# A change to a kernel

A Trainium2 kernel in Tile. Each change is traced through the code before it is run; then its result is given, and at the end why.

## The inputs

From the reference program:

~~~python
D_MODEL = 1024
BATCH = 1
SEQ = 1024
DEPTH = 1
DEC_BATCH = 1
DEC_SEQ = 256
PAST_LEN = 128
D_CONV = D_MODEL
CONV_WIDTH = 3
D_MLSTM = D_MODEL
N_MLSTM_HEADS = 4
HEAD_DIM = D_MLSTM // N_MLSTM_HEADS
CHUNK = 128
N_GATE_SLOTS = 4
D_IN = 4 * D_CONV + 5 * D_MLSTM + N_GATE_SLOTS * N_MLSTM_HEADS + 2 * D_MODEL
EPS = 1e-6
NEG_BIG = -1e30
kernel_name = "hybrid_conv_mlstm_bidir_encoder"
_drawn_inputs = setup_inputs
def setup_inputs(seed: int = 0) -> dict:
    key = jax.random.key(seed)
    ks = jax.random.split(key, 20)
    f32 = jnp.float32
    D = D_MODEL
    nrm = lambda k, shape, s: jax.random.normal(k, shape, f32) * s
    forget_base = 3.0 + jnp.linspace(0.0, 3.0, N_MLSTM_HEADS, dtype=f32)
    b_gates = jnp.stack([
        nrm(ks[0], (DEPTH, N_MLSTM_HEADS), 0.1),
        forget_base + nrm(ks[1], (DEPTH, N_MLSTM_HEADS), 0.1),
        nrm(ks[2], (DEPTH, N_MLSTM_HEADS), 0.1),
        forget_base + nrm(ks[3], (DEPTH, N_MLSTM_HEADS), 0.1),
    ], axis=1)
    return {
        "x_prompt": nrm(ks[4], (BATCH, SEQ, D), 1.0),
        "x_sample": nrm(ks[5], (DEC_BATCH, DEC_SEQ, D), 1.0),
        "c_prompt": nrm(ks[6], (BATCH, D), 1.0),
        "c_sample": nrm(ks[7], (DEC_BATCH, D), 1.0),
        "w_ada": nrm(ks[8], (DEPTH, D, 3 * D), 0.1 * D ** -0.5),
        "b_ada": nrm(ks[9], (DEPTH, 3 * D), 0.02),
        "norm_g": 1.0 + nrm(ks[10], (DEPTH, D), 0.02),
        "w_in": nrm(ks[11], (DEPTH, D, D_IN), D ** -0.5),
        "b_gates": b_gates,
        "conv_w": nrm(ks[12], (DEPTH, CONV_WIDTH, D_CONV), CONV_WIDTH ** -0.5),
        "conv_b": nrm(ks[13], (DEPTH, D_CONV), 0.02),
        "mh_norm_g": 1.0 + nrm(ks[14], (DEPTH, D_MLSTM), 0.02),
        "w_proj_conv": nrm(ks[15], (DEPTH, D_CONV, D), D_CONV ** -0.5),
        "w_proj_mlstm": nrm(ks[16], (DEPTH, D_MLSTM, D), D_MLSTM ** -0.5),
        "w_out": nrm(ks[17], (DEPTH, D, D), D ** -0.5),
        "final_norm_g": 1.0 + nrm(ks[18], (D,), 0.02),
    }
def setup_inputs(seed=0):
    import zlib
    import numpy as np
    out = dict(_drawn_inputs(seed))
    spreads = {}
    factors = {'b_ada': 6.929,
     'norm_g': 8.0,
     'b_gates': 4.101,
     'conv_b': 172.109,
     'mh_norm_g': 200.0,
     'w_proj_mlstm': 3.117,
     'final_norm_g': 22.149}
    for name, (base, spread) in spreads.items():
        noise = np.random.default_rng([zlib.crc32(name.encode()), seed]).standard_normal(out[name].shape)
        drawn = base * np.exp(spread * noise) if base else spread * noise
        out[name] = jnp.asarray(drawn.astype(out[name].dtype))
    for name, factor in factors.items():
        out[name] = (out[name] * factor).astype(out[name].dtype)
    return out
~~~

## The kernel

This version passes the check below. Parts that the changes do not touch are left out, as marked.

~~~python
from contextlib import ExitStack
from itertools import chain
import concourse.bass as bass
import concourse.tile as tile
from concourse import mybir
from concourse.masks import make_identity
from concourse._compat import with_exitstack
F32 = mybir.dt.float32
F32R = mybir.dt.float32r
AF = mybir.ActivationFunctionType
ALU = mybir.AluOpType
DRAM = bass.MemoryType.DRAM
PSUM = bass.MemoryType.PSUM
P = 128
D = 1024
KT = D // P
T0, T1 = 1024, 256
T = T0 + T1
NH = 4
HD = 256
NC = T // P
EPS = 1e-6
NEG = -1e30
QC_F32 = False
OBS = [(0, 384), (384, 256), (640, 384), (1024, 256)]
HBS = [(0, T // 2), (T // 2, T // 2)]
TH2 = T // 2
TQ = T // 4
SEQS = [(0, 8), (8, 2)]
CB, CC, CX, CZ, CQ, CK, CV, CO, CMZ, CGP, CGM = (
    0, 1024, 2048, 3072, 4096, 5120, 6144, 7168, 8192, 9216, 9232)
def fp(ap):
    return ap.bitcast(F32)
@with_exitstack
def encoder_kernel(
    ctx: ExitStack,
# ... lines 37 to 40 left out
):
    nc = tc.nc
    V, A, G, PE = nc.vector, nc.scalar, nc.gpsimd, nc.tensor
    dma = nc.sync.dma_start
    def x_rows(c):
        return x_prompt[0, c * P:(c + 1) * P, :] if c < 8 else x_sample[0, (c - 8) * P:(c - 7) * P, :]
    def y_rows(c):
        return y_prompt[0, c * P:(c + 1) * P, :] if c < 8 else y_sample[0, (c - 8) * P:(c - 7) * P, :]
    win = w_in[0].rearrange("(k p) n -> p k n", p=P)
    wada = w_ada[0].rearrange("(k p) n -> p k n", p=P)
# ... lines 51 to 53 left out
    const = ctx.enter_context(tc.tile_pool(name="const", bufs=1))
    dram = ctx.enter_context(tc.tile_pool(name="dram", bufs=1, space=DRAM))
    pstack = ctx.enter_context(ExitStack())
    misc = [pstack.enter_context(tc.tile_pool(name="psA", bufs=2, space=PSUM))]
    def misc_tile():
        return misc[0].tile([P, 512], F32, tag="misc", name="misc")
    a_dr = dram.tile([P, P], F32, name="a_dr")
    zc_dr = dram.tile([D, T], F32, name="zc_dr")
    gb_dr = dram.tile([2, D], F32, name="gb_dr")
    yc_dr = dram.tile([D, T], F32, name="yc_dr")
    ym_dr = dram.tile([D, T], F32, name="ym_dr")
    og_dr = dram.tile([D, T], F32, name="og_dr")
    th_dr = dram.tile([2 * D, T], F32, name="th_dr")
    h12_dr = dram.tile([D // 2, TH2], F32, name="h12_dr")
    ident = const.tile([P, P], F32, name="ident")
    make_identity(nc, ident[:])
    masks = const.tile([P, 2, P], F32, name="masks")
    G.memset(masks[:], 0.0)
    G.affine_select(out=masks[:, 0, :], in_=masks[:, 0, :], pattern=[[-1, P]], compare_op=ALU.is_ge,
                    fill=NEG, base=0, channel_multiplier=1)
    G.affine_select(out=masks[:, 1, :], in_=masks[:, 1, :], pattern=[[1, P]], compare_op=ALU.is_ge,
                    fill=NEG, base=0, channel_multiplier=-1)
    ones = const.tile([P, P], F32, name="ones")
    G.memset(ones[:], 1.0)
    zero = const.tile([P, 1], F32, name="zero")
    V.memset(zero[:], 0.0)
    RC, RNG, RMH, RCW, RCB, RSH, NR = 0, 16, 24, 32, 56, 64, 80
    r0stack = ctx.enter_context(ExitStack())
    rows = r0stack.enter_context(tc.tile_pool(name="rows", bufs=1, side="right")).tile([P, P], F32, name="rows")
    dma(rows[0:8, :], c_prompt.rearrange("a (r p) -> (a r) p", p=P))
    dma(rows[8:16, :], c_sample.rearrange("a (r p) -> (a r) p", p=P))
    dma(rows[RSH:RSH + 16, :], b_ada[0, 0:2 * D].rearrange("(r p) -> r p", p=P))
    dma(rows[RNG:RNG + 8, :], norm_g.rearrange("a (r p) -> (a r) p", p=P))
    dma(rows[RMH:RMH + 8, :], mh_norm_g.rearrange("a (r p) -> (a r) p", p=P))
    dma(rows[RCW:RCW + 24, :], conv_w.rearrange("a w (r p) -> (a w r) p", p=P))
    dma(rows[RCB:RCB + 8, :], conv_b.rearrange("a (r p) -> (a r) p", p=P))
    cols = const.tile([P, P], F32, name="cols")
    pt = misc_tile()
    PE.transpose(pt[:, :NR], rows[:NR, :], ident[:NR, :NR])
    V.tensor_copy(cols[:, :NR], pt[:, :NR])
    r0stack.close()
    mhq = const.tile([P, KT], F32, name="mhq")
    V.tensor_scalar(out=mhq[:], in0=cols[:, RMH:RMH + 8], scalar1=0.25, scalar2=None, op0=ALU.mult)
    cwh = const.tile([P, 32], F32, name="cwh")
    V.tensor_scalar(out=cwh[:], in0=cols[:, RCW:RCW + 32], scalar1=0.5, scalar2=None, op0=ALU.mult)
    b16 = const.tile([16, 1], F32, name="b16")
    dma(b16[:], b_gates.rearrange("a s h -> (a s h)").rearrange("(x o) -> x o", o=1))
    def rsqrt_newton(pool, out, v, n):
        r = pool.tile([P, n], F32, tag="rs_r", name="rs_r")
        t = pool.tile([P, n], F32, tag="rs_t", name="rs_t")
        A.activation(r[:], v, AF.Sqrt, bias=zero[:, 0:1], scale=1.0)
        V.reciprocal(r[:], r[:])
        V.tensor_tensor(out=t[:], in0=r[:], in1=r[:], op=ALU.mult)
        V.tensor_tensor(out=t[:], in0=t[:], in1=v, op=ALU.mult)
        V.tensor_scalar(out=t[:], in0=t[:], scalar1=-0.5, scalar2=1.5, op0=ALU.mult, op1=ALU.add)
        V.tensor_tensor(out=out, in0=t[:], in1=r[:], op=ALU.mult)
    def load_pair(pool, src, ca, cb, bufs):
        raws = []
        for j in range(2):
            raw = pool.tile([P, 4, 2 * P], F32, tag="raw", bufs=bufs, name="raw")
            if cb == ca + P:
                dma(raw[:], src[:, 4 * j:4 * j + 4, ca:ca + 2 * P])
            else:
                dma(raw[:, :, 0:P], src[:, 4 * j:4 * j + 4, ca:ca + P])
                dma(raw[:, :, P:2 * P], src[:, 4 * j:4 * j + 4, cb:cb + P])
            raws.append(raw)
        return raws
    def split_w(pool, src, eng, shape=(P, 4, P)):
        wh = pool.tile(list(shape), F32R, tag="wh", name="wh")
        wl = pool.tile(list(shape), F32R, tag="wl", name="wl")
        A.copy(wh[:], src)
        eng.tensor_tensor(out=wl[:], in0=src, in1=fp(wh[:]), op=ALU.subtract)
        return wh, wl
    s1 = const.tile([P, KT, 2], F32, name="s1")
    shf = const.tile([P, KT, 2], F32, name="shf")
    def quarter(pool, nm):
        return tuple(pool.tile([P, 4, TH2], F32R, name=nm + part) for part in "HL")
    wstack = ctx.enter_context(ExitStack())
# ... lines 132 to 211 stand in the diff
            for n, (st_, m_) in enumerate(((wh, mh), (wh, ml), (wl, mh))):
                for q in range(2):
                    PE.matmul(acc[:, q, 0:TQ], st_[:, k, :], m_[:, q * TQ:(q + 1) * TQ],
                              start=k == 0 and n == 0, stop=k == 3 and n == 2)
        return acc[:, :, 0:TQ]
    def two(ap):
        return ap.rearrange("p (q t) -> p q t", q=2)
# ... lines 219 to 225 stand in the diff
        def comb(x, y, op):
            t = cp.tile([P, 4, P], F32, tag="comb", name="comb")
            V.tensor_tensor(out=t[:], in0=x, in1=y, op=op)
            return t[:]
        def plus(ps, t, dst=None):
            if dst is None:
                dst = qtile()[:]
            V.tensor_tensor(out=two(dst), in0=ps, in1=two(t), op=ALU.add)
# ... lines 234 to 264 stand in the diff
        V.scalar_tensor_tensor(out=out, in0=th, scalar=1.0, in1=x, op0=ALU.add, op1=ALU.mult)
    def keep(t):
# ... lines 267 to 281 stand in the diff
            def f(t):
                tanh_half(t, t)
                to[sl.start] = t
            return f
        def second(sl):
            def f(t):
                th = qtile()[:]
                tanh_half(th, t)
                times_1p(th, th, t)
                t = to[sl.start]
                times_1p(t, t, th)
                dma(og_dr[n * P:(n + 1) * P, sl], t)
            return f
        def hi_first(t):
            tanh_half(t, t)
            th = to["z"]
            times_1p(t, t, th)
            dma(og_dr[n * P:(n + 1) * P, hi_], t)
        def hi_second(t):
            th = qtile()[:]
# ... lines 302 to 308 stand in the diff
        cv = ab.tile([P, T], F32, tag="cv", name="cv")
# ... lines 310 to 316 stand in the diff
            V.scalar_tensor_tensor(out=cv[:, lo + 1:hi], in0=u[:, lo:hi - 1], scalar=w0, in1=cv[:, lo + 1:hi],
                                   op0=ALU.mult, op1=ALU.add)
            V.scalar_tensor_tensor(out=cv[:, lo:hi - 1], in0=u[:, lo + 1:hi], scalar=w2, in1=cv[:, lo:hi - 1],
                                   op0=ALU.mult, op1=ALU.add)
        def silu_into(dst):
            def f(t):
                th = qtile()[:]
                tanh_half(th, t)
# ... lines 325 to 401 stand in the diff
    hp2 = hstack.enter_context(tc.tile_pool(name="hp2", bufs=1, side="right"))
    B[0, 1] = quarter(hp2, "b01")
    with tc.tile_pool(name="hr", bufs=4, side="right") as hr:
        for i in range(4):
            r = hr.tile([P, TH2], F32, tag="r", name="r")
            dma(r[:], h12_dr[i * P:(i + 1) * P, :])
            put((B[0, 1][0][:, i, :], B[0, 1][1][:, i, :]), r[:], V)
    bstack = ctx.enter_context(ExitStack())
    misc[0] = bstack.enter_context(tc.tile_pool(name="psB", bufs=3, space=PSUM))
    psM = bstack.enter_context(tc.tile_pool(name="psM", bufs=1, space=PSUM))
    def acc_tile():
        return psM.tile([P, 512], F32, tag="acc", bufs=2, name="acc")
    TQS = [(q * TQ, TQ) for q in range(4)]
    def proj_t(ws, q, m=P):
        full = acc_tile()
        acc = full[0:m]
        for kt in range(KT):
            wh, wl = ws[kt // 4]
            bh, bl = (t[:, kt % 4, (q % 2) * TQ:(q % 2 + 1) * TQ] for t in B[kt // 4, q // 2])
            k = kt % 4
            PE.matmul(acc[:, :TQ], wh[:, k, :], bh, start=kt == 0, stop=False)
            PE.matmul(acc[:, :TQ], wh[:, k, :], bl, start=False, stop=False)
            PE.matmul(acc[:, :TQ], wl[:, k, :], bh, start=False, stop=kt == KT - 1)
        return acc
    def load_w2(col):
        raws = load_pair(wp, win, col, col + P, 3)
        for nb in range(2):
            yield [split_w(wp, r[:, :, nb * P:(nb + 1) * P], G) for r in raws]
    gcol = const.tile([P, 4, 2, NH, NC], F32, name="gcol")
    decay = const.tile([P, 2, NH, NC], F32, name="decay")
    HC = NH * NC
    def gates():
        gt = gpool
        graw = gt.tile([P, KT, 16], F32, name="graw")
        dma(graw[:], win[:, :, CGP:CGP + 16])
        gh = gt.tile([P, KT, 16], F32R, name="gh")
        gl = gt.tile([P, KT, 16], F32R, name="gl")
        V.tensor_copy(gh[:], graw[:])
        V.tensor_tensor(out=gl[:], in0=graw[:], in1=fp(gh[:]), op=ALU.subtract)
        gw = [(gh[:, 0:4, :], gl[:, 0:4, :]), (gh[:, 4:8, :], gl[:, 4:8, :])]
        gr = gt.tile([16, T], F32, name="gr")
        for q, (t0, tn) in enumerate(TQS):
            acc = proj_t(gw, q, 16)
            A.activation(gr[:, t0:t0 + tn], acc[0:16, :tn], AF.Identity, bias=b16[:, 0:1], scale=1.0)
            yield
        def small(nm):
            return gt.tile([P, 2, HC], F32, name=nm)
        pg = misc_tile()
        for c in range(NC):
            PE.transpose(pg[:, c * 16:(c + 1) * 16], gr[:, c * P:(c + 1) * P], ident[0:16, 0:16])
        pgv = pg[:, 0:NC * 16].rearrange("p (c d s h) -> p s d h c", d=2, s=2, h=NH)
        f, i_, e, s, z, q = (small(nm) for nm in ("gf", "gi", "ge", "gs", "gz", "gq"))
        for d in range(2):
            V.tensor_copy(f[:, d].rearrange("p (h c) -> p h c", c=NC), pgv[:, 1, d])
            V.tensor_copy(i_[:, d].rearrange("p (h c) -> p h c", c=NC), pgv[:, 0, d])
        V.scalar_tensor_tensor(out=e[:], in0=f[:], scalar=-1.0, in1=f[:], op0=ALU.mult, op1=ALU.min)
        A.activation(e[:], e[:], AF.Exp, bias=zero[:, 0:1], scale=1.0)
        V.tensor_scalar(out=s[:], in0=e[:], scalar1=2.0, scalar2=None, op0=ALU.add)
        V.reciprocal(s[:], s[:])
        V.tensor_tensor(out=s[:], in0=s[:], in1=e[:], op=ALU.mult)
        V.tensor_tensor(out=z[:], in0=s[:], in1=s[:], op=ALU.mult)
        V.tensor_scalar(out=q[:], in0=z[:], scalar1=1.0 / 15.0, scalar2=None, op0=ALU.mult)
        for k in (13, 11, 9, 7, 5, 3):
            V.scalar_tensor_tensor(out=q[:], in0=q[:], scalar=1.0 / k, in1=z[:], op0=ALU.add, op1=ALU.mult)
        V.scalar_tensor_tensor(out=q[:], in0=q[:], scalar=1.0, in1=s[:], op0=ALU.add, op1=ALU.mult)
        V.tensor_scalar(out=f[:], in0=f[:], scalar1=0.0, scalar2=None, op0=ALU.min)
        V.scalar_tensor_tensor(out=f[:], in0=q[:], scalar=-2.0, in1=f[:], op0=ALU.mult, op1=ALU.add)
        yield
        tri = gt.tile([P, 2, P], F32, name="tri")
        for d in range(2):
            V.tensor_scalar(out=tri[:, d, :], in0=masks[:, 1 - d, :], scalar1=0.0, scalar2=None, op0=ALU.is_ge)
        pb = misc_tile()
        for d in range(2):
            PE.matmul(pb[:, d * HC:(d + 1) * HC], tri[:, d, :], f[:, d, :], start=True, stop=True)
        b = small("gb")
        V.tensor_copy(b[:].rearrange("p d x -> p (d x)"), pb[:, 0:2 * HC])
        pl = misc_tile()
        PE.matmul(pl[0:1, 0:2 * HC], ones[:, 0:1], f[:].rearrange("p d x -> p (d x)"), start=True, stop=True)
# ... lines 480 to 484 left out
        V.tensor_tensor(out=acv, in0=i_[:], in1=b[:], op=ALU.subtract)
        pa = misc_tile()
        PE.transpose(pa[:, 0:P], ac[:], ident[:])
        ar = gt.tile([P, P], F32, name="ar")
        V.tensor_copy(ar[:], pa[:, 0:P])
        dma(a_dr[:], ar[:])
        cm = gt.tile([P, P], F32, name="cm")
        V.tensor_tensor_scan(out=cm[0:64, :], data0=ar[0:64, :], data1=ar[0:64, :], initial=-3e38,
                             op0=ALU.max, op1=ALU.max)
        V.tensor_tensor_scan(out=cm[64:P, ::-1], data0=ar[64:P, ::-1], data1=ar[64:P, ::-1], initial=-3e38,
                             op0=ALU.max, op1=ALU.max)
        pc = misc_tile()
        PE.transpose(pc[:, 0:P], cm[:], ident[:])
# ... lines 498 to 500 left out
        pm_ = misc_tile()
        PE.transpose(pm_[0:1, 0:P], am[:], ident[:])
        yield
# ... lines 504 to 507 left out
        V.tensor_tensor(out=sm[:], in0=amr[:], in1=bl[:], op=ALU.add)
# ... lines 509 to 512 left out
        def hc(t, d):
            return t[:, d].rearrange("p (h c) -> p h c", c=NC)
        for (c0, n) in SEQS:
            for dst, src in ((d0, bl), (d1, sm)):
                V.tensor_copy(hc(dst, 0)[:, :, c0 + 1:c0 + n], hc(src, 0)[:, :, c0:c0 + n - 1])
                V.tensor_copy(hc(dst, 1)[:, :, c0:c0 + n - 1], hc(src, 1)[:, :, c0 + 1:c0 + n])
        V.tensor_tensor_scan(out=st2[:, 0, 0, :], data0=d0[:, 0, :], data1=d1[:, 0, :], initial=0.0,
                             op0=ALU.add, op1=ALU.max)
        V.tensor_tensor_scan(out=st2[:, 0, 1, ::-1], data0=d0[:, 1, ::-1], data1=d1[:, 1, ::-1], initial=0.0,
                             op0=ALU.add, op1=ALU.max)
        V.tensor_tensor(out=st2[:, 1], in0=st2[:, 0], in1=amr[:], op=ALU.max)
        pbc = misc_tile()
        PE.matmul(pbc[:, 0:4 * HC], ones[0:1, :], st2[:].rearrange("p a d x -> p (a d x)"), start=True, stop=True)
# ... lines 526 to 528 left out
        V.tensor_tensor(out=Gm[:], in0=pc[:, 0:P].rearrange("p (d x) -> p d x", d=2)[:, :, 0:HC], in1=mg[:, 0],
                        op=ALU.max)
        def kind(k):
            return gcol[:, k].rearrange("p d h c -> p d (h c)")
        V.tensor_scalar(out=kind(0), in0=Gm[:], scalar1=-1.0, scalar2=None, op0=ALU.mult)
        V.tensor_tensor(out=kind(1), in0=mg[:, 0], in1=Gm[:], op=ALU.subtract)
        V.tensor_tensor(out=kind(2), in0=b[:], in1=Gm[:], op=ALU.add)
        V.tensor_tensor(out=kind(3), in0=acv, in1=mg[:, 1], op=ALU.subtract)
        dv = decay[:].rearrange("p d h c -> p d (h c)")
        V.tensor_tensor(out=dv, in0=mg[:, 0], in1=mg[:, 1], op=ALU.subtract)
        for t, sc in ((kind(1), 1.0), (kind(2), -1.0), (kind(3), 1.0), (dv, 1.0)):
            A.activation(t, t, AF.Exp, bias=zero[:, 0:1], scale=sc)
        yield
    mstack = ctx.enter_context(ExitStack())
    qkv = mstack.enter_context(tc.tile_pool(name="qkv", bufs=1))
    vNs = []
    for d in range(2):
        vN = qkv.tile([P, NC, HD + 2], F32, name=f"vN{d}")
        G.memset(vN[:, :, HD:HD + 1], 1.0)
        G.memset(vN[:, :, HD + 1:HD + 2], 0.0)
        vNs.append(vN)
    a_rows = a_dr[:].rearrange("(d x) t -> d x t", d=2)
    vp = mstack.enter_context(tc.tile_pool(name="vp", bufs=2))
    qcb = qkv.tile([P, NC, HD + 2], F32, name="qcb")
    ssqm = qkv.tile([P, NC], F32, name="ssqm")
    rstm = qkv.tile([P, NC], F32, name="rstm")
    qT = qkv.tile([P, 2, T], F32, name="qT")
    kTs = [qkv.tile([P, 2, T], F32, name=f"kT{d}") for d in range(2)]
    def split(pool, src, tag, shape, bufs=2, leng=V):
        H = pool.tile(shape, F32R, tag=tag + "H", bufs=bufs, name=tag + "H")
        L = pool.tile(shape, F32R, tag=tag + "L", bufs=bufs, name=tag + "L")
        A.copy(H[:], src)
        leng.tensor_tensor(out=L[:], in0=src, in1=fp(H[:]), op=ALU.subtract)
        return H, L
    def proj_qk(h, col, scale, dst):
        for nb, ws in enumerate(load_w2(col + h * HD)):
            for q, (t0, tn) in enumerate(TQS):
                acc = proj_t(ws, q)
                if scale is None:
                    A.copy(dst[:, nb, t0:t0 + tn], acc[:, :tn])
                else:
                    A.activation(dst[:, nb, t0:t0 + tn], acc[:, :tn], AF.Copy, bias=0.0, scale=scale)
                yield
    def proj_v(h):
        vN = vNs[h % 2]
        pend = []
        def turn(nb, l, vt):
            for j0, jn in ((0, 3), (3, 2)):
                pv = misc_tile()
                for j in range(jn):
                    PE.transpose(pv[:, j * P:(j + 1) * P], vt[:, (j0 + j) * P:(j0 + j + 1) * P], ident[:])
                c = 5 * l + j0
                V.tensor_copy(vN[:, c:c + jn, nb * P:(nb + 1) * P],
                              pv[:, :jn * P].rearrange("p (c d) -> p c d", d=P))
        for nb, ws in enumerate(load_w2(CV + h * HD)):
            for l in range(2):
                vt = vp.tile([P, TH2], F32, tag="vt", name="vt")
                for q in range(2):
                    acc = proj_t(ws, 2 * l + q)
                    A.copy(vt[:, q * TQ:(q + 1) * TQ], acc[:, :TQ])
                    if q == 0:
                        if pend:
                            turn(*pend.pop())
                        yield
                pend.append((nb, l, vt))
                if nb + l < 2:
                    yield
        turn(*pend.pop())
        yield
    Cbuf = qkv.tile([P, 2, HD + 2], F32, name="Cbuf")
    def mlstm(h):
        Cs = {}
        vN, kT = vNs[h % 2], kTs[h % 2]
        def q_state(c, dst):
            tsl = slice(c * P, (c + 1) * P)
            pq = psM.tile([P, 512], F32, tag="qc", bufs=1, name="pq")
            if QC_F32:
                for kd in range(2):
                    PE.matmul(pq[:, 0:HD + 2], qT[:, kd, tsl], Cs["C"][:, kd, :], start=kd == 0, stop=kd == 1)
            else:
                qH, qL = split(mp_, qT[:, :, tsl], "q", [P, 2, P], leng=G)
                CH, CL = Cs["H"], Cs["L"]
                for kd in range(2):
                    PE.matmul(pq[:, 0:HD + 2], qH[:, kd, :], CH[:, kd, :], start=kd == 0, stop=False)
                    PE.matmul(pq[:, 0:HD + 2], qH[:, kd, :], CL[:, kd, :], start=False, stop=False)
                    PE.matmul(pq[:, 0:HD + 2], qL[:, kd, :], CH[:, kd, :], start=False, stop=kd == 1)
            A.copy(dst, pq[:, 0:HD + 2])
        def prep(d, c):
            tsl = slice(c * P, (c + 1) * P)
            vH, vL = split(mp_, vN[:, c, :], "v", [P, HD + 2])
            pk = misc_tile()
            for kd in range(2):
                PE.transpose(pk[:, kd * P:(kd + 1) * P], kT[:, kd, tsl], ident[:])
# ... lines 622 to 624 left out
            A.activation(wkH[:], pk[:, :HD], AF.Copy, bias=0.0, scale=wcol)
            V.scalar_tensor_tensor(out=wkL[:], in0=pk[:, :HD], scalar=wcol, in1=fp(wkH[:]), op0=ALU.mult,
                                   op1=ALU.subtract)
# ... lines 628 to 631 left out
        def state(d, c, first):
            vH, vL, wkH, wkL = ahead.pop(0)
            if todo:
                ahead.append(prep(*todo.pop(0)))
            pu = psM.tile([P, 2, 512], F32, tag="u", bufs=1, name="pu")
            for db in range(2):
                dsl = slice(db * P, (db + 1) * P)
                PE.matmul(pu[:, db, 0:HD + 2], wkH[:, dsl], vH[:], start=True, stop=False)
# ... lines 640 to 657 left out
        def chunk_pair(c0, n, g):
# ... lines 659 to 702 left out
            def tail2(j):
# ... lines 704 to 707 left out
                src = pv[:, :HD]
                if c > c0:
                    V.scalar_tensor_tensor(out=hm, in0=qcf[:, j, :HD], scalar=aw[:, j, 0:1], in1=src,
                                           op0=ALU.mult, op1=ALU.add)
                    src = hm
# ... lines 713 to 747 left out
    def mlstm_out(h, tbs):
# ... lines 749 to 751 left out
        V.tensor_scalar(out=sv, in0=sv, scalar1=1.0 / HD, scalar2=EPS, op0=ALU.mult, op1=ALU.add)
# ... lines 753 to 755 left out
        for (t0, tn) in tbs:
            for db in range(2):
                mh = mhq[:, 2 * h + db:2 * h + db + 1]
                r0 = h * HD + db * P
# ... lines 760 to 768 left out
    def load_y(src, t0):
        v = src[:].rearrange("(k p) t -> p k t", p=P)
        res = []
        for k in range(0, KT, 2):
            yH, yL = (yp.tile([P, 2, TH2], F32R, tag="y", name="y") for _ in range(2))
            raw = yr.tile([P, 2, TH2], F32, tag="yraw", name="yraw")
# ... lines 775 to 796 left out
        for (t0, tn) in HBS:
# ... lines 798 to 808 left out
                    wg = wp.tile([P, 4, 2 * P], F32, tag="raw", bufs=3, name="wg")
# ... lines 810 to 820 left out
    def gate_row():
        gacc = [kTs[0][:, s, 0:D] for s in range(2)]
        for j in range(2):
            js = slice(j * 512, (j + 1) * 512)
# ... lines 825 to 835 left out
        for _ in it:
            pass
    def proj_by_quarter(col, scale, dst, qs):
        ws2 = list(load_w2(col))
        for q in qs:
            t0, tn = TQS[q]
            for nb in range(2):
                yield
                acc = proj_t(ws2[nb], q)
# ... lines 845 to 854 left out
    for h in range(NH):
        last = h + 1 == NH
        if not last:
            fill = chain(proj_qk(h + 1, CK, HD ** -0.5, kTs[(h + 1) % 2]), proj_v(h + 1))
            fq = proj_by_quarter(CQ + (h + 1) * HD, 1.0, qT, range(4))
            nfill, nsteps = 16, 18
        else:
            hstack.close()
            yp = ctx.enter_context(tc.tile_pool(name="yp", bufs=13, side="right"))
            yr = mstack.enter_context(tc.tile_pool(name="yr", bufs=1, side="right"))
            fill, fq = zc_units(), iter(())
            nfill, nsteps = 22, 27
        done = 0
        for k, _ in enumerate(mlstm(h)):
# ... lines 869 to 886 left out
        drain(fill)
# ... lines 888 to 892 left out
    ep = ctx.enter_context(tc.tile_pool(name="ep", bufs=2))
# ... lines 894 to 896 left out
    yr = ctx.enter_context(tc.tile_pool(name="yr2", bufs=1))
    def acc_d():
        return psD.tile([P, 512], F32, tag="acc", name="accd")
    def merge(t0, y, mH, mL):
        for n, q, acc in proj_y(wpm, y, acc_d):
# ... lines 902 to 911 left out
    def finish(c0, j0, nch, mH, mL):
        ob = mgp.tile([P, 5, D], F32, tag="ob", name="ob")
        ssq = ep.tile([P, 5, 4], F32, tag="ssq", name="ssq")
        rst = ep.tile([P, 5], F32, tag="rst", name="rst")
        for j in range(nch):
            dma(ob[:, j, :], x_rows(c0 + j0 + j))
        for n4 in range(4):
            ns = slice(n4 * 256, (n4 + 1) * 256)
            pd = [acc_d()[:, :2 * P] for _ in range(nch)]
            for half in range(2):
                raw = wp.tile([P, 4, 2 * P], F32, tag="raw", bufs=3, name="raw")
                dma(raw[:], wo[:, 4 * half:4 * half + 4, ns])
                wh, wl = split_w(wo_p, raw[:], V, (P, 4, 2 * P))
                for j in range(nch):
                    ts_ = slice((j0 + j) * P, (j0 + j + 1) * P)
                    for k in range(4):
                        kt = 4 * half + k
# ... lines 929 to 932 left out
            for j in range(nch):
                smp = 0 if c0 + j0 + j < 8 else 1
# ... lines 935 to 937 left out
                A.activation(t[:], ob[:, j, ns], AF.Square, bias=zero[:, 0:1], scale=1.0,
                             accum_out=ssq[:, j, n4:n4 + 1])
        V.tensor_tensor(out=ssq[:, :nch, 0:2], in0=ssq[:, :nch, 0:2], in1=ssq[:, :nch, 2:4], op=ALU.add)
        V.tensor_tensor(out=rst[:, :nch], in0=ssq[:, :nch, 0], in1=ssq[:, :nch, 1], op=ALU.add)
        V.tensor_scalar(out=rst[:, :nch], in0=rst[:, :nch], scalar1=1.0 / D, scalar2=EPS, op0=ALU.mult, op1=ALU.add)
# ... lines 943 to 952 left out
    for ib, (t0, tn) in enumerate(HBS):
# ... lines 954 to 965 left out
def kernel(**inputs):
# ... lines 967 to 973 left out
    for name in _INS:
        a = _np.ascontiguousarray(inputs[name])
        arrays[f"in_{name}_dram"] = a
        args.append(nc.dram_tensor(f"in_{name}_dram", a.shape, _mybir.dt.from_np(a.dtype), kind="ExternalInput").ap())
    for i, (shape, dtype) in enumerate(_OUTS):
        dt = _mybir.dt.from_np(_np.dtype(dtype))
        args.append(nc.dram_tensor(f"out_{i}_dram", shape, dt, kind="ExternalOutput").ap())
# ... lines 981 to 984 left out
~~~

## The check

Each version is built for the chip and then run in the instruction-level simulator with its race detector on. The run must end, and the outputs must be finite and agree with the reference within bounds. A version can fail by a data race, a semaphore race, a deadlock, NaN or inf, wrong values, a read of memory that it has not written, or a refusal by the build. The simulator fills memory that was never written with NaN and refuses most reads of bytes that still belong to an earlier tile. Tile gives a tile its slot at its first write; tiles of one tag take their slots in the order in which the code first writes them, while other ready work may be reordered; a deadlock over slots is found when the kernel is built.

## Change 1, to the kernel above

~~~diff
--- before.py
+++ after.py
@@ -132,80 +132,104 @@
     wp = wstack.enter_context(tc.tile_pool(name="wp", bufs=4))
     xstack = ctx.enter_context(ExitStack())
     cp = xstack.enter_context(tc.tile_pool(name="cp", bufs=5))
-    xp = xstack.enter_context(tc.tile_pool(name="xp", bufs=8))
-    ht = {}
-    for i in range(4):
-        for j in range(2):
-            ht[i + 4 * j] = xp.tile([P, T], F32, tag="xt", name="ht")
-    with tc.tile_pool(name="st", bufs=1, side="right") as st, tc.tile_pool(name="psS", bufs=1, space=PSUM) as psS:
-        xin = []
-        for c in range(NC):
-            xin.append(st.tile([P, D], F32, tag="xin", bufs=NC, name="xin"))
-            dma(xin[c][:], x_rows(c))
-        def ps_tile():
-            return psS.tile([P, 512], F32, tag="s", bufs=6, name="pada")
-        cst = st.tile([P, KT, 4], F32R, name="cst")
-        cv_ = cols[:, 0:16].rearrange("p (s k) -> p k s", s=2)
-        V.tensor_copy(cst[:, :, 0:2], cv_)
-        V.tensor_tensor(out=cst[:, :, 2:4], in0=cv_, in1=fp(cst[:, :, 0:2]), op=ALU.subtract)
-        psh, psc = [ps_tile() for _ in range(2)], [ps_tile() for _ in range(2)]
-        for kt in range(KT):
-            wa = st.tile([P, D], F32, tag="wa", bufs=10, name="wa")
-            dma(wa[:], wada[:, kt, D:2 * D])
-            wah = st.tile([P, D], F32R, tag="wah", bufs=2, name="wah")
-            wal = st.tile([P, D], F32R, tag="wal", bufs=2, name="wal")
-            A.copy(wah[:], wa[:])
-            V.tensor_tensor(out=wal[:], in0=wa[:], in1=fp(wah[:]), op=ALU.subtract)
-            wb_ = st.tile([P, D], F32, tag="wa", bufs=10, name="wb")
-            dma(wb_[:], wada[:, kt, 0:D])
-            for j in range(2):
-                js = slice(j * 512, (j + 1) * 512)
-                PE.matmul(psc[j][0:4, :], cst[:, kt, :], wah[:, js], start=kt == 0, stop=False)
-                PE.matmul(psc[j][0:4, :], cst[:, kt, :], wal[:, js], start=False, stop=kt == KT - 1)
-                PE.matmul(psh[j][0:2, :], cols[:, kt:kt + 9:8], wb_[:, js], start=kt == 0, stop=kt == KT - 1)
-        for cs in (range(0, 3), range(3, 6), range(6, 8), range(8, 10)):
-            n, t0, tn = len(cs), cs[0] * P, len(cs) * P
-            ssq = st.tile([P, n], F32, tag="ssq", bufs=2, name="ssq")
-            rst = st.tile([P, n], F32, tag="rst", bufs=2, name="rst")
-            for j, c in enumerate(cs):
-                junk = st.tile([P, D], F32, tag="junk", name="junk")
-                A.activation(junk[:], xin[c][:], AF.Square, bias=zero[:, 0:1], scale=1.0, accum_out=ssq[:, j:j + 1])
-            V.tensor_scalar(out=ssq[:], in0=ssq[:], scalar1=1.0 / D, scalar2=EPS, op0=ALU.mult, op1=ALU.add)
-            rsqrt_newton(st, rst[:], ssq[:], n)
-            for j, c in enumerate(cs):
-                V.tensor_scalar(out=xin[c][:], in0=xin[c][:], scalar1=rst[:, j:j + 1], scalar2=None, op0=ALU.mult)
-            for kt in (0, 4, 1, 5, 2, 6, 3, 7):
-                px = (misc_tile, ps_tile)[kt % 2]()
-                for j, c in enumerate(cs):
-                    PE.transpose(px[:, j * P:(j + 1) * P], xin[c][:, kt * P:(kt + 1) * P], ident[:])
-                (V.tensor_copy if kt < 4 else A.copy)(ht[kt][:, t0:t0 + tn], px[:, :tn])
-        msh = st.tile([2, D], F32, name="msh")
-        msc = st.tile([4, D], F32, name="msc")
-        pm = misc_tile()
+    xp = xstack.enter_context(tc.tile_pool(name="xp", bufs=17))
+    def half(dt=F32):
+        return xp.tile([P, TH2], dt, tag="xt", name="half")
+    b11, b22, b12, b21 = ([half() for _ in range(4)] for _ in range(4))
+    sstack = ctx.enter_context(ExitStack())
+    psX = sstack.enter_context(tc.tile_pool(name="psX", bufs=1, space=PSUM))
+    def acc2():
+        return psX.tile([P, 2, 512], F32, tag="acc", bufs=3, name="accx")
+    lo_, hi_ = slice(0, TH2), slice(TH2, T)
+    adstack = ctx.enter_context(ExitStack())
+    ad = adstack.enter_context(tc.tile_pool(name="ad", bufs=2, side="right"))
+    xsstack = ctx.enter_context(ExitStack())
+    xs = xsstack.enter_context(tc.tile_pool(name="xs", bufs=2))
+    cst = ad.tile([P, KT, 4], F32R, bufs=1, name="cst")
+    cv_ = cols[:, 0:16].rearrange("p (s k) -> p k s", s=2)
+    V.tensor_copy(cst[:, :, 0:2], cv_)
+    V.tensor_tensor(out=cst[:, :, 2:4], in0=cv_, in1=fp(cst[:, :, 0:2]), op=ALU.subtract)
+    was, xin = [], []
+    def load_x(c):
+        xin.append(xs.tile([P, D], F32, tag="xin", bufs=10, name="xin"))
+        dma(xin[c][:], x_rows(c))
+    def load_a(n):
+        raw = wp.tile([P, KT, P], F32, tag="raw", bufs=3, name="raw")
+        dma(raw[:], win[:, :, CGM + n * P:CGM + (n + 1) * P])
+        return raw
+    psc, psh = acc2(), acc2()
+    for kt in range(KT):
+        wa = ad.tile([P, 2 * D], F32, tag="wa", bufs=6, name="wa")
+        dma(wa[:], wada[:, kt, 0:2 * D])
+        was.append(wa)
+    for c in range(5):
+        load_x(c)
+    fills = [load_a(0)]
+    for c in range(5, 9):
+        load_x(c)
+    for kt in range(KT):
+        wa = was[kt]
+        wah = ad.tile([P, D], F32R, tag="wah", name="wah")
+        wal = ad.tile([P, D], F32R, tag="wal", name="wal")
+        A.copy(wah[:], wa[:, D:2 * D])
+        V.tensor_tensor(out=wal[:], in0=wa[:, D:2 * D], in1=fp(wah[:]), op=ALU.subtract)
         for j in range(2):
             js = slice(j * 512, (j + 1) * 512)
-            A.copy(msc[:, js], psc[j][0:4, :])
-            V.tensor_copy(msh[:, js], psh[j][0:2, :])
-            for r in range(4 * j, 4 * j + 4):
-                PE.transpose(pm[:, 4 * r:4 * r + 4], msc[:, r * P:(r + 1) * P], ident[0:4, 0:4])
-                PE.transpose(pm[:, 32 + 2 * r:34 + 2 * r], msh[:, r * P:(r + 1) * P], ident[0:2, 0:2])
-        pmc = pm[:, 0:32].rearrange("p (r l s) -> p r l s", l=2, s=2)
-        modT = st.tile([P, KT, 2], F32, name="modT")
-        def over(r0):
-            return cols[:, r0:r0 + 8].unsqueeze(2).to_broadcast([P, KT, 2])
-        V.tensor_tensor(out=modT[:], in0=pmc[:, :, 0, :], in1=over(RSH + 8), op=ALU.add)
-        V.tensor_tensor(out=modT[:], in0=pmc[:, :, 1, :], in1=modT[:], op=ALU.add)
-        V.scalar_tensor_tensor(out=s1[:], in0=modT[:], scalar=1.0, in1=over(RNG), op0=ALU.add, op1=ALU.mult)
-        V.tensor_tensor(out=shf[:], in0=pm[:, 32:48].rearrange("p (r s) -> p r s", s=2), in1=over(RSH), op=ALU.add)
+            PE.matmul(psh[0:2, j, :], cols[:, kt:kt + 9:8], wa[:, js], start=kt == 0, stop=kt == KT - 1)
+            PE.matmul(psc[0:4, j, :], cst[:, kt, :], wah[:, js], start=kt == 0, stop=False)
+            PE.matmul(psc[0:4, j, :], cst[:, kt, :], wal[:, js], start=False, stop=kt == KT - 1)
+    msh = ad.tile([2, D], F32, bufs=1, name="msh")
+    msc = ad.tile([4, D], F32, bufs=1, name="msc")
+    pm = misc_tile()
+    for j in range(2):
+        js = slice(j * 512, (j + 1) * 512)
+        A.copy(msc[:, js], psc[0:4, j, :])
+        V.tensor_copy(msh[:, js], psh[0:2, j, :])
+        for r in range(4 * j, 4 * j + 4):
+            PE.transpose(pm[:, 4 * r:4 * r + 4], msc[:, r * P:(r + 1) * P], ident[0:4, 0:4])
+            PE.transpose(pm[:, 32 + 2 * r:34 + 2 * r], msh[:, r * P:(r + 1) * P], ident[0:2, 0:2])
+    pmc = pm[:, 0:32].rearrange("p (r l s) -> p r l s", l=2, s=2)
+    modT = ad.tile([P, KT, 2], F32, bufs=1, name="modT")
+    def over(r0):
+        return cols[:, r0:r0 + 8].unsqueeze(2).to_broadcast([P, KT, 2])
+    def stats(cs):
+        n = len(cs)
+        ssq = xs.tile([P, n], F32, tag="ssq", name="ssq")
+        rst = xs.tile([P, n], F32, tag="rst", name="rst")
+        for j, c in enumerate(cs):
+            junk = xs.tile([P, D], F32, tag="xin", bufs=10, name="junk") if c == 0 else junks[0]
+            if c == 0:
+                junks.append(junk)
+            A.activation(junk[:], xin[c][:], AF.Square, bias=zero[:, 0:1], scale=1.0, accum_out=ssq[:, j:j + 1])
+        V.tensor_scalar(out=ssq[:], in0=ssq[:], scalar1=1.0 / D, scalar2=EPS, op0=ALU.mult, op1=ALU.add)
+        rsqrt_newton(xs, rst[:], ssq[:], n)
+        for j, c in enumerate(cs):
+            V.tensor_scalar(out=xin[c][:], in0=xin[c][:], scalar1=rst[:, j:j + 1], scalar2=None, op0=ALU.mult)
+    def turn(cs, kt, act):
+        n, t0, tn = len(cs), cs[0] * P, len(cs) * P
+        px = misc_tile()
+        for j, c in enumerate(cs):
+            PE.transpose(px[:, j * P:(j + 1) * P], xin[c][:, kt * P:(kt + 1) * P], ident[:])
+        smp = 0 if t0 < T0 else 1
+        t = ((b11, b21), (b12, b22))[t0 // TH2][kt // 4][kt % 4][:, t0 % TH2:t0 % TH2 + tn]
+        sc, sh = s1[:, kt, smp:smp + 1], shf[:, kt, smp:smp + 1]
+        if act:
+            A.activation(t, px[:, :tn], AF.Identity, bias=sh, scale=sc)
+        else:
+            V.tensor_scalar(out=t, in0=px[:, :tn], scalar1=sc, scalar2=sh, op0=ALU.mult, op1=ALU.add)
+    junks = []
+    G0, G1, G2, G3 = range(0, 3), range(3, 5), range(5, 8), range(8, 10)
+    stats(G0)
+    V.tensor_tensor(out=modT[:], in0=pmc[:, :, 0, :], in1=over(RSH + 8), op=ALU.add)
+    V.tensor_tensor(out=modT[:], in0=pmc[:, :, 1, :], in1=modT[:], op=ALU.add)
+    V.scalar_tensor_tensor(out=s1[:], in0=modT[:], scalar=1.0, in1=over(RNG), op0=ALU.add, op1=ALU.mult)
+    V.tensor_tensor(out=shf[:], in0=pm[:, 32:48].rearrange("p (r s) -> p r s", s=2), in1=over(RSH), op=ALU.add)
+    adstack.close()
     hstack = ctx.enter_context(ExitStack())
     hp = hstack.enter_context(tc.tile_pool(name="hp", bufs=1, side="right"))
     B = {(0, 0): quarter(hp, "b00"), (1, 0): quarter(hp, "b10"), (1, 1): quarter(hp, "b11")}
-    sstack = ctx.enter_context(ExitStack())
-    sp = sstack.enter_context(tc.tile_pool(name="sp", bufs=1, side="right"))
-    t1t, t3t = quarter(sp, "t1"), quarter(sp, "t3")
-    t24 = []
     def product(w, mv):
-        acc = psX.tile([P, 2, 512], F32, tag="acc", bufs=3, name="accx")
+        acc = acc2()
         wh, wl = w
         for k in range(4):
             mh, ml = MOV[mv, 0](k), MOV[mv, 1](k)
@@ -219,7 +243,11 @@
     ring = [None]
     def qtile():
         return ring[0].tile([P, TH2], F32, tag="q", name="q")
-    def strassen(ca, cb, o11, o21, o12, o22, early=False):
+    def corner(w1, w2):
+        p1 = qtile()[:]
+        A.copy(two(p1), product(w1, "b11"))
+        return p1, product(w2, "b21")
+    def strassen(ca, cb, o11, o21, o12, o22, pre=None):
         r0, r1 = load_pair(wp, win, ca, cb, 3)
         a11, a21 = r0[:, :, 0:P], r0[:, :, P:2 * P]
         a12, a22 = r1[:, :, 0:P], r1[:, :, P:2 * P]
@@ -234,31 +262,25 @@
             return dst
         def out(o, ps, t):
             o[1](plus(ps, t, o[0]))
-        w1 = split_w(wp, a11, G)
-        w2 = split_w(wp, a12, G)
+        if pre is None:
+            w1 = split_w(wp, a11, G)
+            w2 = split_w(wp, a12, G)
         c1 = comb(a21, a22, ALU.add)
         c2 = comb(c1, a11, ALU.subtract)
         c3 = comb(a11, a21, ALU.subtract)
-        yield
-        p1 = qtile()[:]
-        A.copy(two(p1), product(w1, "b11"))
-        out(o11, product(w2, "b21"), p1)
-        if early:
-            c4 = comb(a12, c2, ALU.subtract)
-            p3 = qtile()[:]
-            A.copy(two(p3), product(split_w(wp, c4, G), "b22"))
-        yield
+        if pre is None:
+            p1, s11 = corner(w1, w2)
+            o11[1](plus(s11, p1, o11[0]))
+        else:
+            p1 = pre
         u2 = plus(product(split_w(wp, c2, G), "t2"), p1)
         u3 = plus(product(split_w(wp, c3, G), "t3"), u2)
         p5 = product(split_w(wp, c1, G), "t1")
         out(o22, p5, u3)
         plus(p5, u2, u2)
         out(o21, product(split_w(wp, a22, G), "t4"), u3)
-        if early:
-            out(o12, two(p3), u2)
-        else:
-            c4 = comb(a12, c2, ALU.subtract)
-            out(o12, product(split_w(wp, c4, G), "b22"), u2)
+        c4 = comb(a12, c2, ALU.subtract)
+        out(o12, product(split_w(wp, c4, G), "b22"), u2)
     def tanh_half(out, in_):
         A.activation(out, in_, AF.Tanh, bias=zero[:, 0:1], scale=0.5)
     def times_1p(out, th, x):
@@ -267,15 +289,15 @@
         pass
     def tanh_in(t):
         tanh_half(t, t)
-    def gate_pair(n):
-        def save(r, sl):
-            def f(t):
-                tanh_half(t, t)
-                dma(th_dr[r * P:(r + 1) * P, sl], t)
-            return f
-        yield from strassen(CGM + n * P, CGM + (n + 1) * P,
+    def save(r, sl):
+        def f(t):
+            tanh_half(t, t)
+            dma(th_dr[r * P:(r + 1) * P, sl], t)
+        return f
+    def gate_pair(n, pre=None):
+        strassen(CGM + n * P, CGM + (n + 1) * P,
                             (None, save(n, lo_)), (None, save(n + 1, lo_)),
-                            (None, save(n, hi_)), (None, save(n + 1, hi_)), early=n == 0)
+                            (None, save(n, hi_)), (None, save(n + 1, hi_)), pre)
     def og_pair(n):
         to = {}
         def first(sl):
@@ -302,7 +324,7 @@
             tanh_half(th, t)
             times_1p(th, th, t)
             to["z"] = th
-        yield from strassen(CO + n * P, CMZ + n * P, (None, first(lo_)), (None, second(lo_)),
+        strassen(CO + n * P, CMZ + n * P, (None, first(lo_)), (None, second(lo_)),
                             (None, hi_first), (None, hi_second))
     def conv_pairs(j, ab):
         u = ab.tile([P, T], F32, tag="u", name="u")
@@ -310,7 +332,7 @@
         w0, w1, w2, wb = (cwh[:, 8 * k + j:8 * k + j + 1] for k in range(4))
         def mul_into(dst):
             return lambda t: G.tensor_tensor(out=dst, in0=dst, in1=t, op=ALU.mult)
-        yield from strassen(CC + j * P, CX + j * P, (u[:, lo_], keep), (None, mul_into(u[:, lo_])),
+        strassen(CC + j * P, CX + j * P, (u[:, lo_], keep), (None, mul_into(u[:, lo_])),
                             (None, mul_into(u[:, hi_])), (u[:, hi_], keep))
         V.tensor_scalar(out=cv[:], in0=u[:], scalar1=w1, scalar2=wb, op0=ALU.mult, op1=ALU.add)
         for lo, hi in ((0, T0), (T0, T)):
@@ -325,77 +347,90 @@
                 times_1p(th, th, t)
                 G.tensor_tensor(out=dst, in0=dst, in1=th, op=ALU.mult)
             return f
-        yield from strassen(CZ + j * P, CB + j * P,
+        strassen(CZ + j * P, CB + j * P,
                             (None, silu_into(cv[:, lo_])), (None, mul_into(cv[:, lo_])),
                             (None, silu_into(cv[:, hi_])), (None, mul_into(cv[:, hi_])))
         dma(yc_dr[j * P:(j + 1) * P, :], cv[:])
     def put(pair, src, eng):
         A.copy(pair[0], src)
         eng.tensor_tensor(out=pair[1], in0=src, in1=fp(pair[0]), op=ALU.subtract)
-    lo_, hi_ = slice(0, TH2), slice(TH2, T)
-    def affine(kt, lo, hi, act):
-        smp, t = (0 if lo < T0 else 1), ht[kt][:, lo:hi]
-        sc, sh = s1[:, kt, smp:smp + 1], shf[:, kt, smp:smp + 1]
-        if act:
-            A.activation(t, t, AF.Identity, bias=sh, scale=sc)
-        else:
-            V.tensor_scalar(out=t, in0=t, scalar1=sc, scalar2=sh, op0=ALU.mult, op1=ALU.add)
-    first = gate_pair(0)
-    for j in range(2):
-        for i in range(4):
-            affine(i + 4 * j, 0, TH2, False)
-            put((B[j, 0][0][:, i, :], B[j, 0][1][:, i, :]), ht[i + 4 * j][:, lo_], V)
-        if j == 0:
-            next(first)
-    for i in range(4):
-        for lo, hi in ((TH2, T0), (T0, T)):
-            affine(i + 4, lo, hi, True)
-        put((B[1, 1][0][:, i, :], B[1, 1][1][:, i, :]), ht[i + 4][:, hi_], V)
-        for lo, hi in ((TH2, T0), (T0, T)):
-            affine(i, lo, hi, True)
-    with tc.tile_pool(name="tt", bufs=1, side="right") as tt:
-        for i in range(4):
-            b11, b12 = ht[i][:, lo_], ht[i][:, hi_]
-            b21, b22 = ht[i + 4][:, lo_], ht[i + 4][:, hi_]
-            dma(h12_dr[i * P:(i + 1) * P, :], b12)
-            x1, x2, x3, x4 = (tt.tile([P, TH2], F32, tag=f"x{k}", name=f"x{k}") for k in range(4))
-            G.tensor_tensor(out=x1[:], in0=b12, in1=b11, op=ALU.subtract)
-            V.tensor_tensor(out=x2[:], in0=b22, in1=x1[:], op=ALU.subtract)
-            V.tensor_tensor(out=x4[:], in0=b21, in1=x2[:], op=ALU.subtract)
-            G.tensor_tensor(out=x3[:], in0=b22, in1=b12, op=ALU.subtract)
-            t2 = xp.tile([P, 2, TH2], F32R, tag="xt", name="t2")
-            t4 = xp.tile([P, 2, TH2], F32R, tag="xt", name="t4")
-            put((t2[:, 0, :], t2[:, 1, :]), x2[:], V)
-            put((t3t[0][:, i, :], t3t[1][:, i, :]), x3[:], V)
-            put((t1t[0][:, i, :], t1t[1][:, i, :]), x1[:], G)
-            put((t4[:, 0, :], t4[:, 1, :]), x4[:], V)
-            t24.append((t2, t4))
+    def sub(out, a, b, eng, op=ALU.subtract):
+        eng.tensor_tensor(out=out, in0=a, in1=b, op=op)
     MOV = {}
     for part in range(2):
         MOV["b11", part] = lambda k, part=part: B[0, 0][part][:, k, :]
         MOV["b21", part] = lambda k, part=part: B[1, 0][part][:, k, :]
         MOV["b22", part] = lambda k, part=part: B[1, 1][part][:, k, :]
-        MOV["t1", part] = lambda k, part=part: t1t[part][:, k, :]
+        MOV["t2", part] = lambda k, part=part: t2t[part][:, k, :]
         MOV["t3", part] = lambda k, part=part: t3t[part][:, k, :]
-        MOV["t2", part] = lambda k, part=part: t24[k][0][:, part, :]
-        MOV["t4", part] = lambda k, part=part: t24[k][1][:, part, :]
-    psX = sstack.enter_context(tc.tile_pool(name="psX", bufs=1, space=PSUM))
-    with tc.tile_pool(name="r1", bufs=9, side="right") as ring[0]:
-        gens = [first] + [gate_pair(n) for n in range(2, 16, 2)]
-        next(gens[0])
-        next(gens[1])
-        next(gens[1])
-        for g in gens:
-            for _ in g:
-                pass
+        MOV["t1", part] = lambda k, part=part: t1t[k][part][:]
+        MOV["t4", part] = lambda k, part=part: t4t[k][part][:]
+    with tc.tile_pool(name="r1", bufs=8, side="right") as ring[0]:
+        for kt in range(KT):
+            turn(G0, kt, kt % 2 == 1)
+        stats(G1)
+        wf = [split_w(wp, fills[0][:, 4 * j:4 * j + 4, :], G) for j in range(2)]
+        for i in range(4):
+            turn(G1, i, i % 2 == 1)
+            put((B[0, 0][0][:, i, :], B[0, 0][1][:, i, :]), b11[i][:], V)
+        for i in range(4):
+            turn(G1, 4 + i, i % 2 == 1)
+            put((B[1, 0][0][:, i, :], B[1, 0][1][:, i, :]), b21[i][:], (V, G)[i % 2])
+        load_x(9)
+        fills += [load_a(n) for n in (2, 4)]
+        pre = {}
+        p1 = qtile()[:]
+        A.copy(two(p1), product(wf[0], "b11"))
+        pre[0] = p1
+        stats(G2)
+        for i in range(4):
+            turn(G2, i, False)
+            turn(G2, 4 + i, True)
+        stats(G3)
+        for i in range(4):
+            turn(G3, 4 + i, i % 2 == 1)
+            put((B[1, 1][0][:, i, :], B[1, 1][1][:, i, :]), b22[i][:], (V, G)[i % 2])
+        for i in range(4):
+            turn(G3, i, i % 2 == 1)
+            dma(h12_dr[i * P:(i + 1) * P, :], b12[i][:])
+        xsstack.close()
+        sp = sstack.enter_context(tc.tile_pool(name="sp", bufs=1))
+        t2t, t3t = quarter(sp, "t2"), quarter(sp, "t3")
+        def fill(n, ps):
+            o = qtile()[:]
+            V.tensor_tensor(out=two(o), in0=ps, in1=two(pre[n]), op=ALU.add)
+            save(n, lo_)(o)
+        fill(0, product(wf[1], "b21"))
+        wf = [split_w(wp, fills[1][:, 4 * j:4 * j + 4, :], G) for j in range(2)]
+        pre[2], ps = corner(*wf)
+        fill(2, ps)
+        wf = [split_w(wp, fills[2][:, 4 * j:4 * j + 4, :], G) for j in range(2)]
+        x2, x3, x1, x4 = b11, b22, b12, b21
+        for i in range(4):
+            sub(x3[i][:], b22[i][:], b12[i][:], V)
+        for i in range(4):
+            sub(x1[i][:], b12[i][:], b11[i][:], V)
+            sub(x2[i][:], x3[i][:], b11[i][:], V, ALU.add)
+            put((t2t[0][:, i, :], t2t[1][:, i, :]), x2[i][:], V)
+        pre[4], ps = corner(*wf)
+        fill(4, ps)
+        for i in range(4):
+            put((t3t[0][:, i, :], t3t[1][:, i, :]), x3[i][:], V)
+            sub(x4[i][:], b21[i][:], x2[i][:], G)
+        t1t, t4t = [], []
+        for dst, src, eng in ((t1t, x1, G), (t4t, x4, V)):
+            for i in range(4):
+                h, l = half(F32R), half(F32R)
+                put((h[:], l[:]), src[i][:], eng)
+                dst.append((h, l))
+        for n in range(0, 16, 2):
+            gate_pair(n, pre.get(n))
         for n in range(KT):
-            for _ in og_pair(n):
-                pass
-    with tc.tile_pool(name="r2", bufs=6, side="right") as ring[0], \
+            og_pair(n)
+    with tc.tile_pool(name="r2", bufs=5, side="right") as ring[0], \
             tc.tile_pool(name="ab", bufs=1, side="right") as ab:
         for j in range(KT):
-            for _ in conv_pairs(j, ab):
-                pass
+            conv_pairs(j, ab)
     sstack.close()
     xstack.close()
     pstack.close()
~~~

### Trace

1. Hunks in order.
 (a) Setup: pool `xp` goes from 8 tiles of [P, T] to 17 of [P, TH2]. `psS` disappears and `psX` (3 × 2 banks) opens early. Pools `ad` (right) and `xs` (left) replace `st`. The ada matmuls, statistics and transposes are rewritten, with the affine fused into `turn`.
 (b) `strassen` loses its yields and `early` and gains `pre`; `corner` is new.
 (c) `save` is hoisted; `gate_pair`, `og_pair` and `conv_pairs` become plain calls.
 (d) The main body: the `turn`/`put` order, three prefetched corners, in-place x1..x4, `sp` moved left, t1/t4 placed in `xp`, and rings of 8 and 5 instead of 9 and 6.

2. Ada matmuls. `wa` now holds columns 0:2D. `psh` reads `wa[:, js]` (shift, 0:D) and `wah` comes from `wa[:, D:2 * D]` (scale), the same halves as before. `psc[0:4, j, :]` is a 2 KiB slice, so each accumulation group has its own bank. The Trainium skill says a first matmul's flag clears its whole bank over the written quadrants; the four groups (psc and psh, j=0 and 1) sit in four banks, so none clears another. PSUM: 2 + 6 = 8 banks, exactly full.

3. `wa` has 6 slots for 8 loads, all issued ahead of use. Could loads 6 and 7 block the sync queue for ever? They need `wa[0]` and `wa[1]` freed by `A.copy`, the subtract and the matmuls at kt=0 and 1. Those need `cst`, which comes from `cols`, copied from the transpose of `rows`, filled by DMAs issued earlier, and two free `acc` slots. Nothing there depends on an x load, so no cycle.

4. Tag `xin`, 10 slots. First writes: xin 0..8, then junk at `stats(G0)` with c==0, then xin 9 after the `turn(G0, ...)` loop. The eleventh tile needs one freed slot. xin[0..2] have their last reads in those eight turns, before `load_x(9)`. The junk lives until `stats(G3)`, which reads xin 9, but xin 9 can use xin[0]'s slot. `junks = []` is executed before the first `stats` call. Closed.

5. `turn` by hand.
 G0: t0=0, tn=384, columns 0:384 of b11/b21.
 G1: t0=384, tn=256, columns 384:640.
 G2: t0=640, 640//640=1, columns 0:384 of b12/b22, smp 0.
 G3: t0=1024, columns 384:640, smp 1.
 Every half is fully written. kt//4 picks b11 or b21 and b12 or b22, agreeing with B[0,0], B[1,0] and B[1,1]. `s1` and `shf` are written on VectorE before the first turn in code order. The operands are legal: one PSUM tensor plus [P,1] scalars, on VectorE or ScalarE.

6. In-place differences. `x2, x3, x1, x4 = b11, b22, b12, b21`. First every x3 = b22−b12 goes into b22, after B[1,1] was made from b22. Then for each i, x1 = b12−b11 goes into b12, after the `h12_dr` DMA read it, and x2 = x3+b11 goes into b11. x1 reads b11 before x2 overwrites it. Later x4 = b21−x2. Old values: x2 = b22−(b12−b11), the same; x4 the same. The split of x2 precedes no later change of x2. The tracked write-after-read edges cover the DMA.

7. Slots of `xt`, the tightest count. The 16 halves take 16 slots in the order b11, b21, then b12[0], b22[0] and so on; one is free. Before t1t, b11 is done (last read: the x4 subtract) and so is b22 (the t3t split): 1+8 = 9 free. t1t takes 8, leaving 1, and its splits release the four b12: 5 free. t4t: 5→3, b21[0] released→4; 4→2→3; 3→1→2; 2→0. It fits with none left over; 16 slots would fall short at the last pair.
 Would a strictly rotating assignment change that? The sixth new tile would then want b21[0]'s slot while b21[0] still waits for its split. The code's comments do not speak of it, but Tile's allocation takes from the free slots, not by rotation, so the count above applies. No later write of t1t or t4t is needed to free what an earlier one needs.

8. Ring r1, 8 slots. Held: pre[0], pre[2], pre[4]; the three fill outputs leave with their DMAs. Gate pair 0 adds u2, u3 and one output at a time: at most about 6 in serial order. Og pairs: p1 is gone after u2; t11, u2, u3, t22, z, t21, th make 7 at most. Ring r2, 5 slots: in the second conv product p1, t11, th, u2, then u3 after p1 goes; later u2, u3, an output and at most one th. It fits.

9. `pre` path. `fill(n, ps)` adds product(a12, b21) to p1 and saves row block n, lo_; `strassen` with `pre` skips o11 and uses p1 in u2. For n=0, 2, 4 the weights are `fills[n/2]`, k 0..3 as a11 and 4..7 as a12, columns CGM+n·P. The names match, and `raw` [P, 8, 128] and [P, 4, 256] are both 4096 bytes. Tag raw has 3 slots: `fills` uses three, each released by its splits before the pair loads. wh/wl have 4 slots, with at most two unfinished pairs. `w1` is unread when `pre` is given. The later `fill = chain(...)` rebinds a name no longer called.

10. Space in bytes.
 Printed const 4512, wp 28672, cp 10240, xp 43520: 86944.
 With xs (40960+256) and ad (128+49152+16384+8192+64=73920): 202080.
 With xs, hp 61440 and r1 20480: 210080.
 With sp 40960 instead: 209824.
 Conv phase: 86944+40960+61440+12800+10240 = 212384.
 The passing version's conv phase: 4512+28672+10240+40960+61440+40960+15360+10240 = 212384, identical, so unseen const tiles cannot push the new peak past what fitted.

11. Pool nesting. Left: xs closes before sp opens; sstack (psX, sp) closes before xstack. Right: ad closes before hp, then r1, then r2/ab. All last-in first-out. Bytes of ad reused by hp and of xs by sp are ordered through the tile releases.

12. Generators. Both bare `yield`s in `strassen` are removed, and the three callers drop `yield from`, so the bodies run on call. MOV lambdas read `t2t`, `t1t`, `t4t` late, after assignment. `corner` and `qtile` run only inside the r1 block.

13. Weighing. No fault was found. The riskiest access is the t1t/t4t reuse of `xt` slots, closed by `xp` having bufs=17 against the count of step 7. A stall there, if slots are handed out otherwise, would be the likeliest failure. The forecast is a pass.

Verdict before the run: it passes the check (chance of passing: 80 in 100).

### Result

The version passed the check.

## Why change 1 passed

A near version was refused by the build:

~~~text
ValueError: Not enough space for pool "ab" with 10 kb per partition, max_allocated=0 in MemoryType.SB. There was 7.9375 kb per partition left
  Pool allocated at kernel.py:431
  line 1017, in kernel: encoder_kernel(tc, *args)
~~~

From that version to this one:

~~~diff
--- before.py
+++ after.py
@@ -428,5 +428,5 @@
         for n in range(KT):
             og_pair(n)
-    with tc.tile_pool(name="r2", bufs=6, side="right") as ring[0], \
+    with tc.tile_pool(name="r2", bufs=5, side="right") as ring[0], \
             tc.tile_pool(name="ab", bufs=1, side="right") as ab:
         for j in range(KT):
~~~

SBUF space in the conv phase is where it could most easily have broken. `xp` grows from 8 tiles of [P, T] (40960 bytes a partition) to 17 of [P, TH2] (43520), one extra 2560-byte half. What pays for it is the line `tc.tile_pool(name="r2", bufs=5, side="right")`, down from 6 slots (15360) to 5 (12800).

The near version differs only there. With 6 slots the build refused pool "ab" with 10 kb and 7.9375 kb left, that is 8128 bytes for the 10240 of `u` and `cv`, short by 2112. One ring slot returns 2560: 10688 are left, 448 to spare. The rule, that the pools open together must fit one partition, comes from the message. By the printed lines the conv phase sums to 212384 bytes before and after. In the passing kernel six slots fitted because `xp` was 2560 smaller.

Five slots also suffice for the values: the second conv product needs `p1`, the o11 output, `th`, `u2`, then `u3`, and `p1` is last read by `u2`.

`bufs=17` keeps t1t and t4t supplied: 9 free halves, 8 taken, 4 returned, then 5 down to 0 at the last pair. Sixteen would likely stall there (not run).

On a chip. No chip run of this version is shown, and a pass in the simulator leaves that open.

The trace in hindsight. Step 10 decided it: 86944 + 40960 + 61440 + 12800 + 10240 = 212384, equal to the old total, both sums recounted. The last sentence of step 12 is false: `corner` and `qtile` do not run only inside the r1 block, since `conv_pairs` reaches both through `strassen` inside the r2 block, where `ring[0]` is the r2 pool, as step 8 itself counts; this does no harm. The other steps hold on recount. Step 13 ranked the `xt` slots as riskiest; the near run shows the 448-byte margin was also tight, which step 10 covered without stating it. Step 7's doubt about rotating slots is settled for this build: the sixth new tile would have needed the slot of `b21[0]`, and no deadlock came. Step 10 allowed for possible left-out const tiles by comparison with the old total. Step 8's counts are bounds taken in serial order, and the pass bears them out.

To carry over. When a change adds slots to a long-lived pool, add up every pool open with it in each later phase, in bytes, and check both that a shrunken ring makes room and that its remaining slots still cover the values alive together.
